# A change to a kernel

A Trainium2 kernel in raw Bass. Each change is traced through the code before it is run; then its result is given, and at the end why.

## The inputs

From the reference program:

~~~python
D_MODEL = 2048
BATCH = 1
SEQ = 512
DEPTH = 1
DEC_BATCH = 8
DEC_SEQ = 8
PAST_LEN = 2048
PAGE_SIZE = 128
ATT_WIDTH = D_MODEL // 2
SSM_WIDTH = D_MODEL - ATT_WIDTH
HEAD_DIM = 128
N_ATT_HEADS = ATT_WIDTH // HEAD_DIM
SSM_GROUP = 16
N_SSM_GROUPS = SSM_WIDTH // SSM_GROUP
SSM_STATE = 64
D_FF = 4 * D_MODEL
Q_BLOCK = 128
ALPHA = (2 * DEPTH) ** 0.25
BETA = (8 * DEPTH) ** -0.25
LN_EPS = 1e-5
N_MOD = 6
IN_COLS = 3 * ATT_WIDTH + N_ATT_HEADS + SSM_WIDTH
SCALE = HEAD_DIM ** -0.5
FORGET_BIAS_LO = 2.0
FORGET_BIAS_HI = 10.0
kernel_name = "fox_s5_parallel_heads_deepnorm_adaln_step"
~~~

The reference program's inputs, by name, type and shape:

~~~text
x_prompt: float32 [1, 512, 2048]
x_sample: float32 [8, 8, 2048]
c_prompt: float32 [1, 2048]
c_sample: float32 [8, 2048]
cache_k: float32 [1, 160, 128, 8, 128]
cache_v: float32 [1, 160, 128, 8, 128]
cache_logf: float32 [1, 160, 128, 8]
state_ssm_re: float32 [1, 8, 64, 64]
state_ssm_im: float32 [1, 8, 64, 64]
page_table: int32 [8, 16]
w_ada: float32 [1, 2048, 12288]
b_ada: float32 [1, 12288]
w_in: float32 [1, 2048, 4104]
b_f: float32 [1, 8]
w_o: float32 [1, 2048, 2048]
a_re: float32 [1, 64, 64]
a_im: float32 [1, 64, 64]
log_dt: float32 [1, 64]
b_re: float32 [1, 64, 64, 16]
b_im: float32 [1, 64, 64, 16]
c_re: float32 [1, 64, 16, 64]
c_im: float32 [1, 64, 16, 64]
d_skip: float32 [1, 64, 16]
w_glu: float32 [1, 64, 16, 32]
b_glu: float32 [1, 64, 32]
ln1_g: float32 [1, 2048]
ln1_b: float32 [1, 2048]
w_up: float32 [1, 2048, 8192]
w_down: float32 [1, 8192, 2048]
ln2_g: float32 [1, 2048]
ln2_b: float32 [1, 2048]
~~~

## The kernel

This version passes the check below. Parts that the changes do not touch are left out, as marked.

~~~python
import math
from contextlib import ExitStack
import concourse.bass as bass
from concourse import mybir
ALU = mybir.AluOpType
ACT = mybir.ActivationFunctionType
AX = mybir.AxisListType
F32 = mybir.dt.float32
F32R = mybir.dt.float32r
I32 = mybir.dt.int32
P = 128
D = 2048
KC = D // P
SEQ = 512
NB = 8
NQ = 8
NS = NB * NQ
NT = SEQ // P
# ... lines 19 to 25 left out
G = 64
GC = 16
NST = 64
T = 8
NCH = SEQ // T
NJ = NCH + NB
GP = G // 2
# ... lines 33 to 48 left out
CW = 512
# ... lines 50 to 61 left out
def program(nc, a, o):
    with ExitStack() as ctx:
        base = 16512
        end = 229368
        def at(name, shape, off, dt=F32):
            n = 4
            for s in shape[1:]:
                n *= s
            assert base + off + n <= end, (name, base + off + n, end)
            return nc.alloc_sbuf_tensor_at(name, shape, dt, offset=base + off)
# ... lines 72 to 88 left out
        def S(name):
            if name in REUSED:
                name = REUSED[name][0]
            if name not in sems:
                sems[name] = ctx.enter_context(nc.semaphore(name))
            return sems[name]
# ... lines 95 to 102 left out
        W0 = 20224
        ident = const("ident", [P, P])
# ... lines 105 to 132 left out
        R0 = X0 + 73728
        ps = [ctx.enter_context(nc.psum_tensor(f"ps{i}", [P, 512], F32)) for i in range(8)]
# ... lines 135 to 172 left out
        def split_act(e, g, gl, first, hid):
# ... lines 174 to 176 left out
            nc.scalar.activation(whi[gl % NW][:, :, :], raw[gl % NR][:, :, :], ACT.Copy).then_inc(S("w_hi"), 1)
        def split_dve(e, g, gl):
            e.wait_ge(S("w_hi"), g + 1)
            nc.vector.tensor_tensor(wlo[gl % NW][:, :, :], raw[gl % NR][:, :, :],
                                    whi[gl % NW][:, :, :].bitcast(F32), ALU.subtract).then_inc(S("w_lo"), 1)
# ... lines 182 to 186 left out
        def pe_chunk(e, c, g0, gl0, kinds, nk, hi, lo, sm, free, after=None, need=None):
# ... lines 188 to 218 left out
        def norm_dve(e, own, name, src, t, wait, rnd=0, dst=None, st=None):
# ... lines 220 to 233 left out
            dst = src[0:r, :] if dst is None else dst
# ... lines 235 to 259 left out
        def turn_keep(e, t):
            for i, (tt, q) in enumerate(GROUPS):
# ... lines 262 to 264 left out
                if t < NT:
                    dst, src = xv[:, 4 * q:4 * q + 4, t * P:t * P + P], ps[4 + i % 2][:, :].rearrange(
                        "p (k n) -> p k n", k=4)
                else:
                    dst, src = xsv[:, 8 * q:8 * q + 8, :], ps[4 + i % 2][:, :].rearrange("p (k n) -> p k n", k=8)
                nc.scalar.activation(dst, src, ACT.Copy).then_inc(S("a_val"), 1)
        def modulate(e, own, j):
# ... lines 272 to 282 left out
            sh = modT[:, ks, 1:1 + NB].unsqueeze(3).to_broadcast(shape)
            own(nc.vector.tensor_tensor(v, v, sc, ALU.mult))
            nc.vector.tensor_tensor(v, v, sh, ALU.add).then_inc(S("m_val"), 1)
            for k in (4 * j + 1, 4 * j + 3):
                e.wait_ge(S("m_hi"), k + j + 1)
                nc.vector.tensor_tensor(xlo[:, k, :], xv[:, k, :], xhi[:, k, :].bitcast(F32),
                                        ALU.subtract).then_inc(S("m_low"), 1)
            e.wait_ge(S("m_hi"), 5 * j + 5)
            nc.vector.tensor_tensor(xsm[:, ks, NS:2 * NS], xsv[:, ks, :], xsm[:, ks, 0:NS].bitcast(F32),
                                    ALU.subtract).then_inc(S("m_low"), 1)
        def modulate_high(e, j):
            for k in range(4 * j, 4 * j + 4):
                e.wait_ge(S("m_val"), k + j + 1)
                nc.scalar.activation(xhi[:, k, :], xv[:, k, :], ACT.Copy).then_inc(S("m_hi"), 1)
            e.wait_ge(S("m_val"), 5 * j + 5)
            ks = slice(4 * j, 4 * j + 4)
            nc.scalar.activation(xsm[:, ks, 0:NS], xsv[:, ks, :], ACT.Copy).then_inc(S("m_hi"), 1)
        def modulate_low(e, k):
            e.wait_ge(S("m_hi"), k + k // 4 + 1)
            nc.gpsimd.tensor_tensor(xlo[:, k, :], xv[:, k, :], xhi[:, k, :].bitcast(F32),
                                    ALU.subtract).then_inc(S("m_lo"), 1)
        def turn_dve(e, own, name, t, shift):
            for i, (tt, q) in enumerate(GROUPS):
# ... lines 306 to 318 left out
                else:
# ... lines 320 to 323 left out
                    sh = modT[:, shift * KC + 8 * q:shift * KC + 8 * q + 8, 1:1 + NB]
# ... lines 325 to 336 left out
        def turn_act(e, name, i):
            e.wait_ge(S(name + "_val"), NGR + i + 1)
            nc.scalar.activation(turn_dst(i, 0), turn_src(i), ACT.Copy).then_inc(S(name + "_hi"), 1)
        def turn_pool(e, name, i):
            e.wait_ge(S(name + "_hi"), i + 1)
            nc.gpsimd.tensor_tensor(turn_dst(i, 1), turn_src(i), turn_dst(i, 0).bitcast(F32),
                                    ALU.subtract).then_inc(S(name + "_lo"), 1)
# ... lines 344 to 394 left out
        def ada_event_pe(e, ev):
            kind, m = ev
            i = gate_index(m)
            if kind == "turn":
                e.wait_ge(S("ada_g"), m + 1)
                e.wait_ge(S("ada_m"), m)
                done = sum(1 for k in range(ADA1, m) if gate_index(k) is not None)
                if done:
                    e.wait_ge(S("gate_row"), done)
# ... lines 404 to 440 left out
        def p_sp(e):
# ... lines 442 to 445 left out
            for i, src in enumerate([qs_d, o["k_sample"][0].rearrange("b q h d -> (b q) (h d)"), us_d]):
# ... lines 447 to 449 left out
            for i, n in enumerate(["a_re", "a_im"]):
                e.dma_start(prmr[:, i, :], a[n][0].rearrange("(gp r) n -> gp (r n)", r=2)).then_inc(S("prm_in"), 16)
            e.dma_start(ldi[:, :], a["log_dt"]).then_inc(S("prm_in"), 16)
            e.dma_start(d32i[:, :], a["d_skip"][0].rearrange("(gp r) c -> gp (r c)", r=2)).then_inc(S("prm_in"), 16)
# ... lines 454 to 459 stand in the diff
            nc.gpsimd.tensor_copy(hsel[:, :, :], ident[0:H, 0:H].unsqueeze(2).to_broadcast([H, H, P])).then_inc(
                S("hsel"), 1)
            ada_ready(e)
            nc.gpsimd.tensor_tensor(eye16[:, :], ident[0:32, 0:16], ident[0:32, 16:32], ALU.add).then_inc(
# ... lines 464 to 474 left out
                            kout[t % 2][:, :]).then_inc(S(f"k_out{t % 2}"), 16)
            e.wait_ge(S("lf_out"), 32)
# ... lines 477 to 482 stand in the diff
            for t in range(NT):
                e.wait_ge(S(f"out{t}"), len(PJ))
            e.wait_ge(S("csum"), len(PJ))
            for i in range(3):
                for b in range(8):
                    mm = nc.tensor.transpose(ps[2 + i][:, b * 64:b * 64 + 64], tok[:, i, b * P:b * P + P],
                                             ident[0:64, 0:64])
# ... lines 490 to 492 left out
            for i in range(2):
                nc.tensor.transpose(ps[0][:, i * 32:i * 32 + 32], prmr[:, i, :], ident[0:GP, 0:GP])
            nc.tensor.matmul(ps[0][:, 64:128], ones[:, :], ldi[:, :], start=True, stop=True)
            nc.tensor.transpose(ps[0][0:32, 256:288], d32i[:, :], ident[0:GP, 0:GP])
            for i in range(2):
                mm = nc.tensor.transpose(ps[0][:, 128 + 8 * i:136 + 8 * i], bgi[:, i, :, :].rearrange("k r e -> k (r e)"),
                                    ident[0:8, 0:8])
# ... lines 500 to 503 left out
            nc.tensor.transpose(ps[5][0:NS, NT * H:NT * H + H], logf[:, SEQ:], ident[0:H, 0:H]).then_inc(S("lfT"), 1)
# ... lines 505 to 526 left out
            def turn(h):
                for i in range(NT):
# ... lines 529 to 532 left out
                    for k in range(i + 1):
                        mm = nc.tensor.transpose(ps[4 + i % 2][:, k * P:k * P + P], pb[h % 2][:, i, k * P:k * P + P],
                                                 ident[:, :])
                    mm.then_inc(S("p_t"), 1)
            def values(h):
# ... lines 538 to 543 stand in the diff
                                          skip_group_check=True)
                mm.then_inc(S("p_acc"), 1)
            scores(0)
            for h in range(H):
# ... lines 548 to 553 stand in the diff
            ada_ready(e)
            for i, dst in enumerate([qTs, kTs]):
                e.wait_ge(S("tokT"), i + 1)
                nc.vector.tensor_scalar(dst[:, :, :], ps[2 + i][:, :].rearrange("p (b n) -> p b n", b=8),
# ... lines 558 to 562 left out
            own(nc.vector.tensor_copy(lfo[:, 0:NT, :], ps[5][:, 0:NT * H].rearrange("p (t h) -> p t h", h=H)))
            nc.vector.tensor_copy(lfo[0:NS, NT, :], ps[5][0:NS, NT * H:NT * H + H]).then_inc(S("lfo"), 1)
            e.wait_ge(S("csum_out0"), 64)
# ... lines 566 to 571 stand in the diff
                    e.wait_ge(S("p_s"), n + 1)
                    d = ps[i][:, i * P:i * P + P]
                    own(nc.vector.tensor_tensor(d, d, diag[:, :], ALU.add))
# ... lines 575 to 577 left out
            for h in range(H):
                if h + 1 < H:
                    maxima(h + 1)
                for i in range(NT):
                    n = 4 * h + i
                    e.wait_ge(S("p_exp"), n + 1)
# ... lines 584 to 596 stand in the diff
                t, hh = n // 2, n % 2
                e.wait_ge(S("kturn"), n + 1)
                if t >= 2:
                    e.wait_ge(S(f"k_out{t % 2}"), 16)
                nc.scalar.activation(kout[t % 2][:, hh * 512:hh * 512 + 512], ps[6 + n % 2][:, :], ACT.Copy).then_inc(
# ... lines 602 to 611 left out
            exps(0)
            for h in range(H):
                if h + 1 < H:
# ... lines 615 to 620 stand in the diff
                    nc.scalar.activation(pT[h % 2][:, 0:i + 1, i * P:i * P + P],
                                         ps[4 + i % 2][:, 0:(i + 1) * P].rearrange("p (k n) -> p k n", n=P),
                                         ACT.Copy).then_inc(S("p_T"), 1)
                e.wait_ge(S("p_acc"), h + 1)
                nc.scalar.activation(qT[:, h, :], ps[6 + h % 2][:, :], ACT.Copy).then_inc(S("p_o"), 1)
        kpad_d = scratch("kpad_d", (G, GC, 15 * GC))
        zs_d = scratch("zs_d", (AW, T, NJ))
# ... lines 628 to 652 stand in the diff
        hs = at("hs", [P, 2, NB, GP], R0 + 47616)
        prm = at("prm", [P, 16, GP], R0 + 51968)
        rt = at("rt", [P, 2, 2, GP], R0 + 54016)
        prmr = at("prmr", [GP, 2, P], R0 + 54528)
        h0 = at("h0", [P, 2, NB, GP], R0 + 56064)
        bgi = at("bgi", [8, 2, 8, GC], R0 + 58112)
        bgT = at("bgT", [P, 2, 8], R0 + 59264)
        d32 = at("d32", [32, GP], R0 + 59776)
        d32i = at("d32i", [GP, 32], R0 + 59904)
        ldi = at("ldi", [1, G], R0 + 60032)
        eye16 = at("eye16", [32, GC], R0 + 60288)
        dT = at("dT", [32, GC], R0 + 60352)
        L16 = at("L16", [P, 2, GP], R0 + 60416)
        h0r = at("h0r", [P, 2, 2, P], R0 + 16384)
        hout = at("hout", [P, 2, 3, P], W0 + 118784)
        zr = at("zr", [P, 8, T, NJ], R0 + 16384)
        NX = GP // 2
        GLN = T * NJ // 2
# ... lines 671 to 679 left out
        def s_sp(e):
            p_done(e)
            for i, n in enumerate(["state_ssm_re", "state_ssm_im"]):
# ... lines 683 to 697 stand in the diff
            e.wait_ge(S("zt"), 1)
            e.dma_start(kpad_d.rearrange("g c w -> (g c) w").rearrange("(p x) w -> p x w", p=P)[:, :, 0:112],
                        zt[:, :, :]).then_inc(S("k_out"), 16)
            e.wait_ge(S("K_ev"), 8)
# ... lines 702 to 709 stand in the diff
                    e.dma_start(zs_d[256 * q:256 * q + 256].rearrange("(g e) t j -> t e g j", e=GC)[t],
                                Z[t * GC:t * GC + GC, 16 * q:16 * q + 16, :]).then_inc(S("z_out"), 16)
            def z_load(q):
# ... lines 713 to 716 left out
            for b in range(8):
# ... lines 718 to 721 left out
                for s in range(T):
                    w = (T - 1 - s) * GC
                    e.dma_start(Mb[b % 3][s * GC:s * GC + GC, :, :],
# ... lines 725 to 740 left out
            for i, n in enumerate(["ssm_re", "ssm_im"]):
                for k in range(2):
                    e.dma_start(o[n + "_sample"][0, 4 * k:4 * k + 4].rearrange("b (gp r) n -> (b gp) (r n)", r=2),
                                hout[:, i, k, :]).then_inc(S("st_out"), 16)
                e.dma_start(o[n + "_prompt"][0, 0].rearrange("(gp r) n -> gp (r n)", r=2),
                            hout[0:GP, i, 2, :]).then_inc(S("st_out"), 16)
# ... lines 747 to 753 left out
        def s_pe(e):
            p_done(e)
            e.wait_ge(S("prm_in"), 160)
            for i in range(2):
# ... lines 758 to 769 stand in the diff
                if b >= 2:
                    e.wait_ge(S("K_ev"), b - 1)
                for q in range(4):
                    gp = 4 * b + q
                    for i in range(2):
                        mm = nc.tensor.matmul(ps[4 + b % 2][0:32, q * P:q * P + P], Kbd[:, i, gp, :],
                                              Y[i][:, gp, 0:T, :], start=i == 0, stop=i == 1)
# ... lines 777 to 779 left out
            def turn(b):
                e.wait_ge(S("X_re"), b + 1)
                e.wait_ge(S("X_im"), b + 1)
                if b >= 2:
                    e.wait_ge(S("X_T"), b - 1)
                for q in range(2):
                    for i in range(2):
                        mm = nc.tensor.transpose(ps[6 + b % 2][:, (2 * q + i) * P:(2 * q + i + 1) * P],
                                                 Xn[b % 2][:, i, q, :, :].rearrange("p s c -> p (s c)"), ident[:, :])
                mm.then_inc(S("X_t"), 1)
            def inputs(b):
# ... lines 791 to 800 left out
                mm.then_inc(S("s_acc"), 1)
# ... lines 802 to 808 left out
            e.wait_ge(S("S_ev"), NX)
# ... lines 810 to 815 left out
            def outputs(b):
# ... lines 817 to 819 left out
                for q in range(4):
                    g = 4 * b + q
                    gp, r = g // 2, g % 2
# ... lines 823 to 846 left out
        def s_pool(e):
            own = owns["pool"]
            p_done(e)
            e.dma_start(pageid[:, :], a["page_table"].rearrange("b (k o) -> (b k) o", o=1)).then_inc(S("pageid"), 16)
            e.dma_start(pages[:, :], a["page_table"].rearrange("(o b) k -> o (b k)", o=1)).then_inc(S("pages_in"), 16)
# ... lines 852 to 874 stand in the diff
        def x_part(e, own, eng, tmp, b, i):
            gs = slice(2 * b, 2 * b + 2)
            sh = [P, 2, T, GC]
            pr, pi = (PR[:, k, gs, :].unsqueeze(3).to_broadcast(sh) for k in (0, 1))
            br, bi = (bb[:, k, gs, :].unsqueeze(2).to_broadcast(sh) for k in (0, 1))
            x = Xn[b % 2][:, i, :, :, :]
            if b:
                e.wait_ge(S(("X_re", "X_im")[i]), b)
            eng.tensor_tensor(x, pr, (br, bi)[i], ALU.mult)
            own(eng.tensor_tensor(tmp[:, :, :, :], pi, (bi, br)[i], ALU.mult))
            return eng.tensor_tensor(x, x, tmp[:, :, :, :], (ALU.subtract, ALU.add)[i])
        def series(own, p, x, inv):
            own(nc.vector.tensor_scalar(p, x, 1.0 / inv[0], None, ALU.mult))
            for c in inv[1:]:
                own(nc.vector.scalar_tensor_tensor(p, p, 1.0 / c, x, ALU.add, ALU.mult))
        def exp_to(own, out, x):
            V = nc.vector
            n, r, q = (Sj[:, j, 0, :] for j in range(3))
            own(V.tensor_scalar(n, x, 1.0 / math.log(2.0), MAGIC, ALU.mult, ALU.add))
            own(V.tensor_scalar(n, n, -MAGIC, None, ALU.add))
            own(V.scalar_tensor_tensor(r, n, -LN1, x, ALU.mult, ALU.add))
            own(V.scalar_tensor_tensor(r, n, -LN2, r, ALU.mult, ALU.add))
            series(own, q, r, [math.factorial(k) for k in (8, 7, 6, 5, 4, 3, 2, 1)])
            own(V.tensor_scalar(n, n, -126.0, 127.0, ALU.max, ALU.min))
            own(V.tensor_scalar(expi[:, :], n, 2.0 ** 23, 127.0 * 2.0 ** 23, ALU.mult, ALU.add))
            own(V.scalar_tensor_tensor(out, q, 1.0, expi[:, :].bitcast(F32), ALU.add, ALU.mult))
        (LDT, ARE, AIM, ARD, ANG, MAG, RED, K0, SIN, COS, DEN, NR_, KRE, KIM, T1, T2) = (
            prm[:, i, :] for i in range(16))
        LR, LI = P9[:, 1, 0, :], P9[:, 1, 1, :]
        V = nc.vector
# ... lines 905 to 911 left out
            nc.vector.tensor_copy(d32[:, :], ps[0][0:32, 256:288]).then_inc(S("prm_ev"), 1)
        def prm_exp(e, own):
            e.wait_ge(S("prm_ev"), 1)
            exp_to(own, LDT, LDT)
            own(V.tensor_tensor(ARD, ARE, LDT, ALU.mult))
            own(V.tensor_tensor(ANG, AIM, LDT, ALU.mult))
            exp_to(own, MAG, ARD)
        def prm_angle(e, own):
            own(V.tensor_scalar(K0, ANG, 1.0 / (2.0 * math.pi), MAGIC, ALU.mult, ALU.add))
            own(V.tensor_scalar(K0, K0, -MAGIC, None, ALU.add))
            own(V.scalar_tensor_tensor(RED, K0, -TP1, ANG, ALU.mult, ALU.add))
            own(V.scalar_tensor_tensor(RED, K0, -TP2, RED, ALU.mult, ALU.add))
            own(V.scalar_tensor_tensor(RED, K0, -TP3, RED, ALU.mult, ALU.add))
            own(V.tensor_scalar(RED, RED, 0.25, None, ALU.mult))
            own(V.tensor_tensor(T1, RED, RED, ALU.mult))
            series(own, SIN, T1, [math.factorial(2 * k + 1) * (-1.0) ** k for k in (4, 3, 2, 1)])
            own(V.scalar_tensor_tensor(SIN, SIN, 1.0, RED, ALU.add, ALU.mult))
            series(own, COS, T1, [-math.factorial(2 * k) * (-1.0) ** k for k in (5, 4, 3, 2, 1)])
            for k in range(2):
                own(V.tensor_scalar(COS, COS, -2.0, 2.0, ALU.mult, ALU.add))
                own(V.tensor_tensor(T1, SIN, SIN, ALU.mult))
                own(V.tensor_tensor(SIN, SIN, COS, ALU.mult))
                own(V.tensor_scalar(COS, T1, 2.0, None, ALU.mult))
            own(V.tensor_scalar(COS, COS, -1.0, 1.0, ALU.mult, ALU.add))
        def prm_gain(e, own):
            own(V.tensor_tensor(DEN, ARE, ARE, ALU.mult))
            own(V.tensor_tensor(T2, AIM, AIM, ALU.mult))
            own(V.tensor_tensor(DEN, DEN, T2, ALU.add))
            own(V.reciprocal(DEN, DEN))
            own(V.memset(P9[:, 0, 0, :], 1.0))
            own(V.memset(P9[:, 0, 1, :], 0.0))
            own(V.tensor_tensor(LR, MAG, COS, ALU.mult))
            own(V.tensor_tensor(LI, MAG, SIN, ALU.mult))
            own(V.tensor_scalar(NR_, LR, -1.0, None, ALU.add))
            own(V.tensor_tensor(KRE, NR_, ARE, ALU.mult))
            own(V.tensor_tensor(T2, LI, AIM, ALU.mult))
            own(V.tensor_tensor(KRE, KRE, T2, ALU.add))
            own(V.tensor_tensor(KRE, KRE, DEN, ALU.mult))
# ... lines 950 to 956 stand in the diff
                V.tensor_tensor(rt[:, 0], P9[:, k - 1], LR.unsqueeze(1).to_broadcast(sh), ALU.mult)
# ... lines 958 to 968 stand in the diff
            e.wait_ge(S("prm_ev"), 2)
# ... lines 970 to 1006 stand in the diff
                x_part(e, own, V, xtmp, b, 0).then_inc(S("X_re"), 1)
            xs(0)
            xs(1)
            for b in range(8):
# ... lines 1011 to 1013 left out
                for q in range(4):
                    gp = 4 * b + q
                    ins = V.scalar_tensor_tensor(Kst[:, gp, 0:GC], eye16[:, :], d32[:, gp:gp + 1],
                                                 Kst[:, gp, 0:GC], ALU.mult, ALU.add)
                ins.then_inc(S("K_ev"), 1)
            for b in range(NX):
                if 1 < b + 1 < NX:
                    xs(b + 1)
                e.wait_ge(S("s_acc"), b + 1)
                V.tensor_copy(Sj[:, :, :, 2 * b:2 * b + 2].rearrange("p j i q -> p q i j"),
                              ps[b % 2][:, 0:4 * NJ].rearrange("p (q i j) -> p q i j", q=2, i=2)).then_inc(
                    S("S_ev"), 1)
            e.wait_ge(S("S_ev"), NX)
            own(V.memset(Hst[:, 0, :, :], 0.0))
            sh = [P, 2, GP]
# ... lines 1029 to 1083 left out
            e.wait_ge(S("X_im"), NX)
            V.tensor_copy(hout[:, :, 0:2, :], ps[0][:, :].rearrange("p (i k n) -> p i k n", i=2, k=2)).then_inc(
                S("h_out"), 1)
            V.tensor_copy(hout[0:GP, :, 2, :], ps[1][0:GP, 0:2 * P].rearrange("p (i n) -> p i n", i=2)).then_inc(
# ... lines 1088 to 1096 left out
        def s_act(e):
            p_done(e)
            for b in range(NX):
                e.wait_ge(S("X_t"), b + 1)
                if b >= 2:
                    e.wait_ge(S("s_acc"), b - 1)
                nc.scalar.activation(XT[b % 2][:, :, :], ps[6 + b % 2][:, :].rearrange("p (q n) -> p q n", q=4),
                                     ACT.Copy).then_inc(S("X_T"), 1)
            e.wait_ge(S("hs"), 1)
            e.wait_ge(S("Hz0"), 1)
            for r in range(2):
                rp = slice(r * 64, r * 64 + 64)
                nc.scalar.activation(Hz[rp, :, 1, r, 0:NCH], Hst[rp, 0:NCH, 1, :].rearrange("p j g -> p g j"),
                                     ACT.Copy).then_inc(S("Hz"), 1)
# ... lines 1111 to 1127 left out
        RING = 12
# ... lines 1129 to 1166 left out
        def cache_pages(e, ns):
            loads = page_list()
            e.wait_ge(S("pages_in"), 16)
            for n in ns:
# ... lines 1171 to 1174 left out
                if k < PAGES:
                    c = b * PAGES + k
                    r = e.value_load(pages[0:1, c:c + 1], min_val=0, max_val=NPOOL - 1)
                    dst, src = pg[n % RING][:, :], a[cache][0][bass.ds(r, 1)].rearrange("o p h d -> (o p) (h d)")
                else:
                    dst, src = pg[n % RING][0:NQ, :], o["v_sample"][0, b].rearrange("q h d -> q (h d)")
                e.dma_start(dst, src).then_inc(S(f"page{n % RING}"), 16)
# ... lines 1182 to 1185 left out
        def d_pool(e):
# ... lines 1187 to 1211 left out
            for b in range(NB):
# ... lines 1213 to 1220 left out
                nc.gpsimd.tensor_tensor(dlo[:, :], draw[:, :], dhi[:, :].bitcast(F32), ALU.subtract).then_inc(
# ... lines 1222 to 1330 left out
        def kt_evac(e, i, odd):
            if i >= 2:
                e.wait_ge(S("s_done"), B("s_done") + i - 1)
            for h in range(odd, H, 2):
# ... lines 1335 to 1337 left out
                else:
                    nc.scalar.activation(KT[i % 2][:, h, :], ps[KTB[h % 4]][:, :], ACT.Copy).then_inc(S("kt_a"), 1)
        def d_act(e):
# ... lines 1341 to 1343 left out
            for i in range(NG):
# ... lines 1345 to 1350 left out
                for half in range(2):
                    nc.scalar.activation(sc[b % 2][:, half, i % KG * 512:i % KG * 512 + 512],
                                         ps[3 + half][:, :], ACT.Copy).then_inc(S("s_cp"), 1)
# ... lines 1354 to 1362 left out
        def d_dve(e):
# ... lines 1364 to 1376 left out
            V.tensor_tensor(pre[:, :, :], offs[:, :].unsqueeze(2).to_broadcast([P, H, PAGE]), pre[:, :, :],
                            ALU.subtract).then_inc(S("D"), 1)
# ... lines 1379 to 1398 left out
            for i in range(NG):
# ... lines 1400 to 1407 left out
                if i % KG == KG - 1:
# ... lines 1409 to 1411 left out
                    V.tensor_tensor(sc[b % 2][:, :, PAST:PAST + NQ],
                                    ps[2][:, 256:272].rearrange("p (a t) -> p a t", a=2),
                                    cm8[:, :].unsqueeze(1).to_broadcast([P, 2, NQ]), ALU.add).then_inc(S("n_ev"), 1)
# ... lines 1415 to 1489 left out
        def f_pool(e):
# ... lines 1491 to 1506 left out
            e.dma_start(grow[:, :], a["ln1_g"].to_broadcast([P, D])).then_inc(S("gb_in"), 16)
            e.dma_start(brow[:, :], a["ln1_b"].to_broadcast([P, D])).then_inc(S("gb_in"), 16)
            for t in range(TILES):
                e.wait_ge(S("x1"), B("x1") + t + 1)
# ... lines 1511 to 1514 left out
            def last_rows():
                e.wait_ge(S("w_used"), UP_END)
                e.dma_start(g2row[0][:, :], gate_prompt(1, slice(0, D))).then_inc(S("last_in"), 16)
                e.dma_start(g2row[1][0:NS, :], gate_sample(1, slice(0, D))).then_inc(S("last_in"), 16)
                e.dma_start(grow2[:, :], a["ln2_g"].to_broadcast([P, D])).then_inc(S("last_in"), 16)
                e.dma_start(brow2[:, :], a["ln2_b"].to_broadcast([P, D])).then_inc(S("last_in"), 16)
# ... lines 1521 to 1523 left out
            for f in range(NF):
                if f == NF - 1:
                    last_rows()
                for i, t in enumerate(RT):
                    e.wait_ge(S("r_hi"), B("r_hi") + 4 * f + i + 1)
                    nc.gpsimd.tensor_tensor(rlo[f % 2][:, t, :], rv[f % 2][:, t, :],
                                            rhi[f % 2][:, t, :].bitcast(F32), ALU.subtract).then_inc(S("r_lo"), 1)
            for t in range(TILES):
# ... lines 1532 to 1535 left out
                dst = (o["y_prompt"][0, t * P:t * P + P] if t < NT else o["y_sample"].rearrange("b q d -> (b q) d"))
                e.dma_start(dst, yt[0:tile_rows(t), t, :]).then_inc(S("out"), 16)
            e.wait_ge(S("out"), 16 * TILES)
        def mix_part(i, lo):
            if i < 4:
                ks = slice(4 * i, 4 * i + 4)
                dst = (xhi, xlo)[lo][:, ks, :]
# ... lines 1543 to 1546 left out
            dst = xsm[:, 8 * i - 32:8 * i - 24, lo * NS:lo * NS + NS]
# ... lines 1548 to 1550 left out
        def mix_high(e, parts):
            for i in parts:
                dst, src = mix_part(i, 0)
                nc.scalar.activation(dst, src, ACT.Copy).then_inc(S("mix_hi"), 1)
        def mix_low(e, eng, parts, done):
            for i in parts:
                e.wait_ge(S("mix_hi"), B("mix_hi") + i + 1)
                dst, src = mix_part(i, 1)
                eng.tensor_tensor(dst, src, mix_part(i, 0)[0].bitcast(F32), ALU.subtract).then_inc(S(done), 1)
# ... lines 1560 to 1562 left out
        def f_act(e):
# ... lines 1564 to 1567 left out
            def evac_o(ch):
# ... lines 1569 to 1572 left out
                nc.scalar.activation(yt[0:NS, NT, n * CW:n * CW + CW], ps[bank(4, c)][64:128, :],
                                     ACT.Copy).then_inc(S("half"), 1)
# ... lines 1575 to 1582 left out
            def evac_f(ch):
                kind, c, g0, ng, x = ch
                e.wait_ge(S("w_used"), g0 + ng)
                if kind == "down":
                    e.wait_ge(S("csm_used"), 4 * x[0] + x[1])
                    nc.scalar.activation(csm[:, :], ps[bank(4, c)][64:128, :], ACT.Copy).then_inc(S("half"), 1)
# ... lines 1589 to 1596 left out
                def high(i):
                    e.wait_ge(S("r_sq"), B("r_sq") + 4 * f + i + 1)
                    nc.scalar.activation(rhi[f % 2][:, RT[i], :], rv[f % 2][:, RT[i], :],
                                         ACT.Copy).then_inc(S("r_hi"), 1)
                relu(RT[0])
                nc.scalar.activation(csu[:, :], ps[bank(4, c)][64:128, :], ACT.Copy).then_inc(S("half"), 1)
# ... lines 1603 to 1609 left out
            def split_f(g):
                if g in TURN_AT:
                    f = TURN_AT[g]
                    e.wait_ge(S("rs_T"), f + 1)
                    nc.scalar.activation(rsm[f % 2][:, :, 0:NS], ps[bank(0, up_chunk(f))][:, 0:4 * NS].rearrange(
                        "p (k n) -> p k n", k=4), ACT.Copy).then_inc(S("rs_hi"), 1)
# ... lines 1616 to 1659 left out
        def f_dve(e):
# ... lines 1661 to 1688 left out
            for t in range(TILES):
# ... lines 1690 to 1693 left out
                V.tensor_tensor(y, y, brow[0:r, :], ALU.add).then_inc(S("x1"), 1)
                def ready():
                    e.wait_ge(S("x1"), B("x1") + t + 1)
# ... lines 1697 to 1752 left out
            def split_f(g):
                if g in TURN_AT:
                    f = TURN_AT[g]
                    e.wait_ge(S("rs_hi"), f + 1)
                    V.tensor_tensor(rsm[f % 2][:, :, NS:], ps[bank(0, up_chunk(f))][:, 0:4 * NS].rearrange(
                        "p (k n) -> p k n", k=4), rsm[f % 2][:, :, 0:NS].bitcast(F32), ALU.subtract).then_inc(
# ... lines 1759 to 1810 left out
        def _(e):
# ... lines 1812 to 1848 left out
            nc.gpsimd.tensor_tensor(wfl[:, :, 0:H], wfr[:, :, :], wfh[:, :, 0:H].bitcast(F32),
                                    ALU.subtract).then_inc(S("wf"), 1)
# ... lines 1851 to 1854 left out
            for c, (kind, col, half) in enumerate(PJ):
                hs = slice(half * CW, half * CW + CW)
                e.wait_ge(S("csum"), c + 1)
                dst = {"q": qs_d, "u": us_d, "k": o["k_sample"][0].rearrange("b q h d -> (b q) (h d)"),
                       "v": o["v_sample"][0].rearrange("b q h d -> (b q) (h d)")}[kind]
                e.dma_start(dst[:, hs], csum[c % 2][:, :]).then_inc(S(f"csum_out{c % 2}"), 16)
# ... lines 1861 to 1878 left out
        def evac(c, t, eng, kind, half):
            src = ps[bank(t, c)]
            if kind in "qk":
                dst = (qT if kind == "q" else kT)[:, half * 4 + t, :]
            elif kind == "u":
                dst = ust[:, t, :, :]
                src = src[:, :].rearrange("p (j s) -> p s j", s=T)
            else:
                dst = vtok[:, t, half * CW:half * CW + CW]
# ... lines 1888 to 1896 left out
        def _(e):
# ... lines 1898 to 1901 left out
            for n in range(ADA1):
# ... lines 1903 to 1905 left out
                nc.scalar.activation(gpart[n % 2][:, :], ps[n % 2][:, :], ACT.Copy).then_inc(S("ada_g"), 1)
# ... lines 1907 to 1918 left out
            nc.scalar.activation(fcum[:, :], fcum[:, :], ACT.Exp, scale=-1.0).then_inc(S("lf_e"), 1)
# ... lines 1920 to 1923 left out
            for g in range(NGT + LAG):
                if g >= 6 and (g - 6) % 4 == 0:
                    n = ADA1 + (g - 6) // 4
                    e.wait_ge(S("ada_used"), NGC * (n + 1))
                    nc.scalar.activation(gpart[n % 2][:, :], ps[5 + n % 2][:, :], ACT.Copy).then_inc(S("ada_g"), 1)
                if g >= NGC + LAG - 1 and (g - LAG + 1) % NGC == 0:
# ... lines 1930 to 1934 left out
                    nc.scalar.activation(csum[c % 2][:, :], ps[bank(4, c)][64:128, :], ACT.Copy).then_inc(S("half"), 1)
# ... lines 1936 to 2084 left out
    arrays, ins, outs = {}, {}, {}
# ... lines 2086 to 2088 left out
        ins[name] = nc.dram_tensor(f"in_{name}", x.shape, mybir.dt.from_np(x.dtype), kind="ExternalInput").ap()
# ... lines 2090 to 2094 left out
~~~

## The check

Each version is built for the chip and then run in the instruction-level simulator with its race detector on. The run must end, and the outputs must be finite and agree with the reference within bounds. A version can fail by a data race, a semaphore race, a deadlock, NaN or inf, wrong values, a read of memory that it has not written, or a refusal by the build. The simulator fills memory that was never written with NaN and refuses most reads of bytes that still belong to an earlier tile.

## Change 1, to the kernel above

~~~diff
--- before.py
+++ after.py
@@ -454,6 +454,15 @@
             for i in range(2):
                 e.dma_start(bgi[:, i, :, :], a["b_glu"][0][:, i * GC:(i + 1) * GC].rearrange(
                     "(k r) e -> k r e", k=8)).then_inc(S("prm_in"), 16)
+            for i, n in enumerate(["c_re", "c_im"]):
+                for k in range(4):
+                    for r in range(2):
+                        e.dma_start(craw[:, i, k, r * 64:r * 64 + 64],
+                                    a[n][0].rearrange("(gp r) c n -> r gp c n", r=2)[r, 8 * k:8 * k + 8]).then_inc(
+                            S("c_raw"), 16)
+            for i, n in enumerate(["b_re", "b_im"]):
+                e.dma_start(bt[:, i, :, :], a[n][0].rearrange("(gp r) n c -> (r n) gp c", r=2)).then_inc(
+                    S("bt_in"), 16)
         def p_pool(e):
             own = owns["pool"]
             e.wait_ge(S("w_used"), NGT)
@@ -477,6 +486,33 @@
             e.wait_ge(S("usb_out"), 128)
             e.wait_ge(S("k_out0"), 32)
             e.wait_ge(S("k_out1"), 32)
+            e.wait_ge(S("bt_in"), 32)
+            e.wait_ge(S("gain"), 1)
+            sh = [P, GP, GC]
+            kr, ki = (prm[:, i, :].unsqueeze(2).to_broadcast(sh) for i in (12, 13))
+            for (dst, x1, x2, op) in ((0, 0, 1, ALU.subtract), (1, 1, 0, ALU.add)):
+                own(nc.gpsimd.tensor_tensor(bb[:, dst], kr, bt[:, x1], ALU.mult))
+                own(nc.gpsimd.tensor_tensor(bbt[:, :, :], ki, bt[:, x2], ALU.mult))
+                ins = nc.gpsimd.tensor_tensor(bb[:, dst], bb[:, dst], bbt[:, :, :], op)
+                if dst == 0:
+                    own(ins)
+            ins.then_inc(S("bb"), 1)
+            e.wait_ge(S("bb"), 1)
+            e.wait_ge(S("powers"), 1)
+            e.wait_ge(S("cc"), 2)
+            for i in range(2):
+                done = ("Y_re", "Y_im")[i]
+                for k in range(2):
+                    gs = slice(GH * k, GH * k + GH)
+                    sh = [P, GH, T + 1, GC]
+                    pr, pi = (P9[:, :, x, gs].rearrange("p t g -> p g t").unsqueeze(3).to_broadcast(sh)
+                              for x in (0, 1))
+                    cr, ci = (cc[:, x, gs, :].unsqueeze(2).to_broadcast(sh) for x in (0, 1))
+                    y = Y[i][:, gs, :, :]
+                    nc.gpsimd.tensor_tensor(y, (cr, ci)[i], pr, ALU.mult)
+                    own(nc.gpsimd.tensor_tensor(ytmp[:, :, :, :], (ci, cr)[i], pi, ALU.mult))
+                    nc.gpsimd.tensor_tensor(y, y, ytmp[:, :, :, :], (ALU.add, ALU.subtract)[i]).then_inc(S(done), 1)
+                    e.wait_ge(S(done), k + 1)
         def p_pe(e):
             e.wait_ge(S("tok_in"), 64)
             ada_ready(e)
@@ -538,6 +574,8 @@
                 e.wait_ge(S("p_T"), 4 * h + 4)
                 if h >= 2:
                     e.wait_ge(S("p_o"), h - 1)
+                else:
+                    e.wait_ge(S("cc"), h + 1)
                 for k in range(NT):
                     mm = nc.tensor.matmul(ps[6 + h % 2][:, k * P:SEQ], vtok[:, k, h * DH:h * DH + DH],
                                           pT[h % 2][:, k, k * P:SEQ], start=k == 0, stop=k == NT - 1,
@@ -548,6 +586,12 @@
                 if h + 1 < H:
                     scores(h + 1)
                 turn(h)
+                if h == 0:
+                    e.wait_ge(S("c_raw"), 256)
+                    for i in range(2):
+                        for k in range(4):
+                            mm = nc.tensor.transpose(ps[6 + i][:, k * P:k * P + P], craw[:, i, k, :], ident[:, :])
+                        mm.then_inc(S("c_T"), 1)
                 values(h)
         def p_dve(e):
             own = owns["dve"]
@@ -566,6 +610,8 @@
             e.wait_ge(S("csum_out1"), 64)
             e.wait_ge(S("ust_out"), 128)
             prm_rows(e)
+            prm_exp(e, own)
+            prm_angle(e, own)
             def maxima(h):
                 for i in range(NT):
                     n = 4 * h + i
@@ -584,13 +630,9 @@
                     own(nc.vector.reciprocal(prc[:, n:n + 1], psum_[:, n:n + 1]))
                     w = pb[h % 2][:, i, 0:(i + 1) * P]
                     nc.vector.tensor_scalar(w, w, prc[:, n:n + 1], None, ALU.mult).then_inc(S("p_n"), 1)
+                if h == 0:
+                    prm_gain(e, own)
                 if h == 1:
-                    prm_exp(e, own)
-                if h == 2:
-                    prm_angle(e, own)
-                if h == 3:
-                    prm_gain(e, own)
-                if h == 4:
                     prm_powers(e, own)
         def p_act(e):
             for n in range(2 * NT):
@@ -615,6 +657,11 @@
                     exps(h + 1)
                 if h >= 2:
                     e.wait_ge(S("p_acc"), h - 1)
+                if h == 1:
+                    for i in range(2):
+                        e.wait_ge(S("c_T"), i + 1)
+                        nc.scalar.activation(cc[:, i], ps[6 + i][:, :].rearrange("p (g c) -> p g c", g=GP), ACT.Copy,
+                                             scale=(1.0, -1.0)[i]).then_inc(S("cc"), 1)
                 for i in range(NT):
                     n = 4 * h + i
                     e.wait_ge(S("p_t"), n + 1)
@@ -628,25 +675,26 @@
         GH = GP // 2
         Y = [at(f"Y{i}", [P, GP, T + 1, GC], W0 + 18432 * i) for i in range(2)]
         Sj = at("Sj", [P, NJ, 2, GP], W0 + 36864)
-        ytmp = [at(f"ytmp{i}", [P, GH, T + 1, GC], W0 + 36864 + 9216 * i) for i in range(2)]
+        ytmp = at("ytmp", [P, GH, T + 1, GC], W0 + 36864)
+        bbt = at("bbt", [P, GP, GC], W0 + 119296)
         expi = at("expi", [P, GP], W0 + 36864 + 8192, I32)
         Z = at("Z", [P, G, NJ], W0 + 36864)
         Hz = at("Hz", [P, GP, 2, 2, NJ], W0 + 55296)
-        craw = at("craw", [P, 2, 4, P], W0 + 55296)
+        craw = at("craw", [P, 2, 4, P], W0 + 36864)
         Kst = at("Kst", [32, GP, T * GC], W0 + 59392)
         Kbd = at("Kbd", [P, 2, GP, 32], W0 + 75776)
         zt = at("zt", [P, 8, 112], W0 + 83968)
         U = at("U", [P, G, NJ], W0 + 92160)
-        Xn = [at(f"Xn{i}", [P, 2, 2, T, GC], W0 + 110592 + 2048 * i) for i in range(2)]
-        XT = [at(f"XT{i}", [P, 4, P], W0 + 114688 + 2048 * i) for i in range(2)]
-        xtmp = at("xtmp", [P, 2, T, GC], W0 + 118784)
-        xtmp2 = at("xtmp2", [P, 2, T, GC], W0 + 119808)
+        Xn = [at(f"Xn{i}", [P, 2, 2, T, GC], W0 + 55296 + 2048 * i) for i in range(2)]
+        XT = [at(f"XT{i}", [P, 4, P], W0 + 87552 + 2048 * i) for i in range(2)]
+        xtmp = at("xtmp", [P, 2, T, GC], W0 + 121344)
+        xtmp2 = at("xtmp2", [P, 2, T, GC], W0 + 119296)
         wbd = at("wbd", [P, 8, 2, P], W0 + 110592)
         zg = at("zg", [P, 8, T * NJ], W0 + 92160)
         Hst = at("Hst", [P, NCH + 1, 2, GP], R0 + 16384)
-        bb = at("bb", [P, 2, GP, GC], R0 + 33280)
-        bt = at("bt", [P, 2, GP, GC], R0 + 37376)
-        cc = at("cc", [P, 2, GP, GC], R0 + 41472)
+        bb = at("bb", [P, 2, GP, GC], W0 + 111104)
+        bt = at("bt", [P, 2, GP, GC], W0 + 40960)
+        cc = at("cc", [P, 2, GP, GC], W0 + 115200)
         Mb = [at(f"Mb{i}", [P, 8, P], R0 + 33280 + 4096 * i) for i in range(3)]
         P9 = at("P9", [P, T + 1, 2, GP], R0 + 49664)
         PR = at("PR", [P, 2, GP, T], R0 + 45568)
@@ -683,15 +731,6 @@
                 for k in range(2):
                     e.dma_start(h0r[:, i, k, :], a[n][0, 4 * k:4 * k + 4].rearrange(
                         "b (gp r) n -> (b gp) (r n)", r=2)).then_inc(S("prm_in"), 16)
-            for i, n in enumerate(["b_re", "b_im"]):
-                e.dma_start(bt[:, i, :, :], a[n][0].rearrange("(gp r) n c -> (r n) gp c", r=2)).then_inc(
-                    S("bt_in"), 16)
-            for i, n in enumerate(["c_re", "c_im"]):
-                for k in range(4):
-                    for r in range(2):
-                        e.dma_start(craw[:, i, k, r * 64:r * 64 + 64],
-                                    a[n][0].rearrange("(gp r) c n -> r gp c n", r=2)[r, 8 * k:8 * k + 8]).then_inc(
-                            S("c_raw"), 16)
             for s in range(T):
                 e.dma_start(U[s * GC:s * GC + GC, :, :], u_d.rearrange("(g c) s j -> s c g j", c=GC)[s]).then_inc(
                     S("U_in"), 16)
@@ -702,8 +741,6 @@
             e.dma_start(kpad_d.rearrange("(gp r) c w -> (r c) gp w", r=2)[:, :, 112:240], Kst[:, :, :]).then_inc(
                 S("k_out"), 16)
             e.wait_ge(S("k_out"), 32)
-            e.wait_ge(S("X_re"), NX)
-            e.wait_ge(S("X_im"), NX)
             def z_store(q):
                 e.wait_ge(S("gelu"), 4 * q + 4)
                 for t in range(T):
@@ -758,12 +795,7 @@
                 for k in range(2):
                     mm = nc.tensor.transpose(ps[1][:, (2 * i + k) * P:(2 * i + k + 1) * P], h0r[:, i, k, :], ident[:, :])
             mm.then_inc(S("prm_T"), 1)
-            e.wait_ge(S("c_raw"), 256)
-            for i in range(2):
-                for k in range(4):
-                    mm = nc.tensor.transpose(ps[2 + i][:, k * P:k * P + P], craw[:, i, k, :], ident[:, :])
-            mm.then_inc(S("c_T"), 1)
-            e.wait_ge(S("Y_re"), 1)
+            e.wait_ge(S("Y_re"), 2)
             e.wait_ge(S("Y_im"), 2)
             e.wait_ge(S("Kbd"), 1)
             for b in range(8):
@@ -852,23 +884,14 @@
             nc.gpsimd.memset(zt[:, :, :], 0.0).then_inc(S("zt"), 1)
             nc.gpsimd.memset(Kbd[:, :, :, :], 0.0).then_inc(S("Kbd0"), 1)
             e.wait_ge(S("s_prm"), 1)
-            e.wait_ge(S("cc"), 1)
-            for k in range(2):
-                gs = slice(GH * k, GH * k + GH)
-                sh = [P, GH, T + 1, GC]
-                pr, pi = (P9[:, :, i, gs].rearrange("p t g -> p g t").unsqueeze(3).to_broadcast(sh) for i in (0, 1))
-                cr, ci = (cc[:, i, gs, :].unsqueeze(2).to_broadcast(sh) for i in (0, 1))
-                nc.gpsimd.tensor_tensor(Y[1][:, gs, :, :], ci, pr, ALU.mult)
-                own(nc.gpsimd.tensor_tensor(ytmp[1][:, :, :, :], cr, pi, ALU.mult))
-                nc.gpsimd.tensor_tensor(Y[1][:, gs, :, :], Y[1][:, gs, :, :], ytmp[1][:, :, :, :],
-                                        ALU.subtract).then_inc(S("Y_im"), 1)
-                e.wait_ge(S("Y_im"), k + 1)
             for b in range(NX):
                 if b >= 2:
                     e.wait_ge(S("X_t"), b - 1)
                 x_part(e, own, nc.gpsimd, xtmp2, b, 1).then_inc(S("X_im"), 1)
             e.wait_ge(S("K_acc"), 8)
             e.wait_ge(S("k_out"), 32)
+            e.wait_ge(S("X_t"), NX)
+            e.wait_ge(S("s_acc"), NX)
             nc.gpsimd.memset(Hz[:, :, :, :, :], 0.0).then_inc(S("Hz0"), 1)
             e.wait_ge(S("s_acc"), NX)
             nc.gpsimd.memset(wbd[:, :, :, :], 0.0).then_inc(S("wbd0"), 1)
@@ -950,7 +973,8 @@
             own(V.tensor_tensor(KIM, LI, ARE, ALU.mult))
             own(V.tensor_tensor(T2, NR_, AIM, ALU.mult))
             own(V.tensor_tensor(KIM, KIM, T2, ALU.subtract))
-            own(V.tensor_tensor(KIM, KIM, DEN, ALU.mult))
+            V.tensor_tensor(KIM, KIM, DEN, ALU.mult).then_inc(S("gain"), 1)
+            e.wait_ge(S("gain"), 1)
         def prm_powers(e, own):
             for k in range(2, T + 1):
                 sh = [P, 2, GP]
@@ -958,11 +982,11 @@
                 own(V.tensor_tensor(rt[:, 1], P9[:, k - 1], LI.unsqueeze(1).to_broadcast(sh), ALU.mult))
                 V.tensor_tensor(P9[:, k, 0], rt[:, 0, 0], rt[:, 1, 1], ALU.subtract)
                 own(V.tensor_tensor(P9[:, k, 1], rt[:, 0, 1], rt[:, 1, 0], ALU.add))
+            V.tensor_copy(rt[:, 0, 0, 0:1], P9[:, T, 0, 0:1]).then_inc(S("powers"), 1)
         def s_dve(e):
             own = owns["dve"]
             p_done(e)
             V = nc.vector
-            KRE, KIM = prm[:, 12, :], prm[:, 13, :]
             e.wait_ge(S("prm_T"), 2)
             nc.vector.tensor_copy(h0[:, :, :, :].rearrange("p i b g -> p (i b g)"), ps[1][:, :]).then_inc(
                 S("prm_ev"), 1)
@@ -970,37 +994,12 @@
             for s in range(T):
                 ins = V.tensor_copy(PR[:, :, :, s], P9[:, T - 1 - s])
             own(ins)
-            e.wait_ge(S("bt_in"), 32)
-            sh = [P, GP, GC]
-            kr, ki = (x.unsqueeze(2).to_broadcast(sh) for x in (KRE, KIM))
-            t512 = Sj[:, 0:8, :, :].rearrange("p a b c -> p (a b c)").rearrange("p (g c) -> p g c", g=GP)
-            for (dst, x1, x2, op) in ((0, 0, 1, ALU.subtract), (1, 1, 0, ALU.add)):
-                own(V.tensor_tensor(bb[:, dst], kr, bt[:, x1], ALU.mult))
-                own(V.tensor_tensor(t512, ki, bt[:, x2], ALU.mult))
-                own(V.tensor_tensor(bb[:, dst], bb[:, dst], t512, op))
-            e.wait_ge(S("c_T"), 1)
-            own(V.tensor_copy(cc[:, 0], ps[2][:, :].rearrange("p (g c) -> p g c", g=GP)))
-            V.tensor_scalar(cc[:, 1], ps[3][:, :].rearrange("p (g c) -> p g c", g=GP), -1.0, None, ALU.mult).then_inc(
-                S("cc"), 1)
-            e.wait_ge(S("cc"), 1)
+            e.wait_ge(S("bb"), 1)
             e.wait_ge(S("Kbd0"), 1)
             for r in range(2):
                 ins = V.tensor_copy(Kbd[r * 64:r * 64 + 64, :, :, r * GC:r * GC + GC], bb[r * 64:r * 64 + 64])
             ins.then_inc(S("Kbd"), 1)
             V.tensor_copy(dT[:, 0:1], d32[:, 0:1]).then_inc(S("s_prm"), 1)
-            for k in range(2):
-                gs = slice(GH * k, GH * k + GH)
-                sh = [P, GH, T + 1, GC]
-                pr, pi = (P9[:, :, i, gs].rearrange("p t g -> p g t").unsqueeze(3).to_broadcast(sh) for i in (0, 1))
-                cr, ci = (cc[:, i, gs, :].unsqueeze(2).to_broadcast(sh) for i in (0, 1))
-                V.tensor_tensor(Y[0][:, gs, :, :], cr, pr, ALU.mult)
-                own(V.tensor_tensor(ytmp[0][:, :, :, :], ci, pi, ALU.mult))
-                ins = V.tensor_tensor(Y[0][:, gs, :, :], Y[0][:, gs, :, :], ytmp[0][:, :, :, :], ALU.add)
-                if k == 0:
-                    own(ins)
-            ins.then_inc(S("Y_re"), 1)
-            e.wait_ge(S("Y_re"), 1)
-            e.wait_ge(S("Y_im"), 2)
             def xs(b):
                 if b >= 2:
                     e.wait_ge(S("X_t"), b - 1)
~~~

### Trace

1. Hunks in order:
 - p_sp gains 16 `craw` loads (`c_raw` to 256) and 2 `bt` loads (`bt_in` to 32).
 - p_pool gains the `bb` products and both Y halves. It uses `bbt`, the single `ytmp`, and semaphores `gain`, `bb`, `powers`, `cc`, `Y_re`, `Y_im`.
 - values(h) gains a `cc` wait for h = 0, 1.
 - PE at h == 0 gains eight transposes of `craw` into ps[6] and ps[7] (`c_T`).
 - p_dve runs `prm_exp` and `prm_angle` before the heads, `prm_gain` at h == 0, `prm_powers` at h == 1.
 - p_act at h == 1 gains two copies ps[6+i] to `cc`.
 - The layout makes `ytmp` a single buffer, moves `craw`, `Xn`, `XT`, `xtmp`, `xtmp2`, `bb`, `bt`, `cc`, and adds `bbt`.
 - s_sp, s_pe, s_pool and s_dve lose the moved work. `gain` and `powers` are new signals.

2. Layout, in bytes from W0.
 - Y0 is 0..18432 and Y1 is 18432..36864.
 - Sj starts at 36864: 72·2·32·4 = 18432, to 55296.
 - `ytmp` is 16·9·16·4 = 9216, so 36864..46080.
 - `craw` is 2·4·128·4 = 4096, so 36864..40960.
 - `bt` is 40960..45056, and `expi` is 45056..45184.
 - `bb` is 111104..115200, `cc` 115200..119296, `bbt` 119296..121344, and `xtmp` 121344..122368.
 - Thus `craw` ends where `bt` starts, and `bt` ends where `expi` starts. The front of Sj, however, lies under `craw`.

3. Who uses the front of Sj while `craw` is live? `exp_to` is unchanged: `n, r, q = (Sj[:, j, 0, :] for j in range(3))`. One j step is 2·32·4 = 256 bytes. So n is 36864..36992, r is 37120..37248 and q is 37376..37504. In `craw`, n is `craw[:, 0, 0, 0:32]`, r is `craw[:, 0, 0, 64:96]` and q is `craw[:, 0, 1, 0:32]`. The vector engine writes all 128 partitions of these bytes. The three scratch rows and the DMA destination are therefore the same bytes.

4. Is the DMA ordered with those writes? The loads are `e.dma_start(craw[:, i, k, r * 64:r * 64 + 64], ...).then_inc(S("c_raw"), 16)`. The printed wait on `c_raw` is PE's `e.wait_ge(S("c_raw"), 256)` at h == 0. On DVE, `prm_exp` starts with `e.wait_ge(S("prm_ev"), 1)`, a signal from the copy of the parameter rows in ps[0]. That follows the `prm_in` transfers, not `c_raw`. The `prm_in` transfers are issued earlier on the same queue. The Trainium skill's DMA page says completion is not FIFO per issuing engine and that only the full semaphore count shows all data landed, and the `prm_in` transfers are the earlier ones, so no queue order helps here. The printed DVE waits right before `prm_rows` (`csum_out0`, `csum_out1`, `ust_out`) name other transfers.

5. Could the order run the other way, DVE first and then DMA? The printed tail of p_sp goes from the `bgi` loads straight to the `craw` loads, with no wait between. The start of p_sp is left out. A wait there on anything after `prm_exp` is impossible, since `prm_exp` depends on the later `prm_in` loads of the same stream. Neither direction is ordered: the DMA's write and DVE's first `V.tensor_scalar(n, x, ...)` are an unordered write pair. Before the change `craw` was at 55296 and loaded in s_sp after `p_done(e)`, clear of this scratch. If the DMA landed first, the exponent would overwrite C coefficients before PE transposes them.

6. Does PE's read make it worse? The transposes follow turn(0), which transposes `pb` normalised by DVE after `prm_exp`, so the read itself falls later than the scratch writes. The damage is the step 4 pair.

7. The `cc` chain, run by hand.
 - PE, h = 0: scores(1), turn(0), transposes (`c_T` = 2), then values(0): `e.wait_ge(S("p_T"), 4)` and the new `e.wait_ge(S("cc"), 1)`. Only after that does `p_acc` become 1.
 - ACT, h = 0: exps(1), four copies raising `p_T` to 4, then `e.wait_ge(S("p_acc"), h + 1)`, that is `p_acc` >= 1, then the qT copy.
 - The `cc` copies sit under `if h == 1:` in the next trip.
 - ACT waits for values(0), and values(0) waits for `cc`, which ACT signals one trip later. Nothing printed increments `cc` elsewhere, so this is a cycle on every schedule.

8. Does anything avoid that cycle? The `else:` branch covers h = 0 and h = 1 with counts 1 and 2, and the ACT wait is at the `for h` body level, so it runs at h = 0. It stands. In program time it comes after DVE's `prm_exp`, which runs before `maxima` and the head loop that feed turn(0).

9. Pool products. `bt_in` 32 and `gain` 1 precede the reads of `bt` and prm rows 12, 13. `gain` rides on the last KIM multiply, and every earlier KRE step is under `own`. The `bbt` reuse and the second `bb` row follow `own(ins)`. All operands are SBUF, so GpSimd may take them. No hazard here.

10. Y on Pool writes `ytmp` over `craw`, `bt` and `expi`. `cc` >= 2 follows the PE reads; `bt` is consumed under `bb` 1; `gain` follows the last use of `expi`. Y is written after `powers`, which follows the awaited P9 writes. The first product has no own wait, but the next instruction's `own` precedes the add and its wait covers both products. No cross-partition read arises.

11. PSUM 6 and 7. The earlier `kout` copies on ACT precede the exps there, and turn(0) depends on exps(0) through DVE, so the transposes come after those reads. The copy for `cc` reads PSUM and writes SBUF on ScalarE, with scale ±1, which is legal.

12. s phase. `Xn` at 55296..59392 and `XT` at 87552..91648 now share Hz's range or lie between `zt` (83968..87552) and U (92160). The Hz memset gained `X_t` and `s_acc` waits for NX. `xtmp2` shares `bbt`, finished before `bb`. s_pe waits `Y_re` 2, matching Pool's two increments. The removed `X_re`/`X_im` waits in s_sp guarded Mb over the old `bb` at R0+33280; `bb` has moved off, so that guard is no longer needed for it.

13. Weighing. Two faults stand. The scratch of `exp_to` overlaps the in-flight `craw` load with no ordering, whatever the timing, and is reached before the first head. The `cc`/`p_acc` cycle is also certain but is reached only at values(0). With the race detector on, the unordered write pair should be reported first, with the hang the close alternative.

Verdict before the run: it fails with a data race (chance of passing: 2 in 100).

### Result

The version failed with a data race.

~~~text
RaceCondition: Single-core race (core 0)
WRITE(Sj_124) without proper synchronization with prior op WRITE(craw_130) that updates c_raw to 16, but this WRITE only waited on c_raw >= 0. The prior op is SDMA packets on HWDGE queue of SP (qSPDynamicHW) engines 0,1,2,3,4,5,6,7 (#278 on engine 0).
Prior Instruction I-789 :  SP DMACopy out=[dt.float32@craw_130_set:[[1024, 128], [1, 1], [1, 64]]] in=[dt.float32@in_c_re_set:[[2048, 8], [64, 16], [1, 64]]] queue=qSPDynamicHW mode=Copy oob_is_err=True cce_op=AluOpType.bypass single_packet=False ant_dge_precooked=False  update:S[c_raw]+=16
Current Instruction I-26010 : DVE TensorScalarPtr wait:S[prm_ev]>=1 out=[dt.float32@Sj_124_set:[[4608, 128], [1, 32]]] in=[dt.float32@prm_153_set:[[512, 128], [1, 32]], 1.4426950408889634, 12582912] op0=AluOpType.mult reverse0=False op1=AluOpType.add reverse1=False apply_transpose=False is_tensor_scalar_addr=False is_scalar_tensor_tensor=False is_tensor_tensor_scan=False negate_second_output=False  update:S[dve_own]++1
~~~

## Trying a fix

Steps 3 to 5 found it: I-26010 writes `Sj_124` after only `prm_ev`, unordered with I-789's `craw_130` write that raises `c_raw`. The scratch rows must leave the DMA destinations. Step 7's `cc`/`p_acc` cycle also holds, so the copies must precede ACT's first `p_acc` wait.

~~~diff
--- before.py
+++ after.py
@@ -658,9 +658,4 @@
                 if h >= 2:
                     e.wait_ge(S("p_acc"), h - 1)
-                if h == 1:
-                    for i in range(2):
-                        e.wait_ge(S("c_T"), i + 1)
-                        nc.scalar.activation(cc[:, i], ps[6 + i][:, :].rearrange("p (g c) -> p g c", g=GP), ACT.Copy,
-                                             scale=(1.0, -1.0)[i]).then_inc(S("cc"), 1)
                 for i in range(NT):
                     n = 4 * h + i
@@ -669,4 +664,9 @@
                                          ps[4 + i % 2][:, 0:(i + 1) * P].rearrange("p (k n) -> p k n", n=P),
                                          ACT.Copy).then_inc(S("p_T"), 1)
+                if h == 0:
+                    for i in range(2):
+                        e.wait_ge(S("c_T"), i + 1)
+                        nc.scalar.activation(cc[:, i], ps[6 + i][:, :].rearrange("p (g c) -> p g c", g=GP), ACT.Copy,
+                                             scale=(1.0, -1.0)[i]).then_inc(S("cc"), 1)
                 e.wait_ge(S("p_acc"), h + 1)
                 nc.scalar.activation(qT[:, h, :], ps[6 + h % 2][:, :], ACT.Copy).then_inc(S("p_o"), 1)
@@ -913,5 +913,5 @@
         def exp_to(own, out, x):
             V = nc.vector
-            n, r, q = (Sj[:, j, 0, :] for j in range(3))
+            n, r, q = (Sj[:, j, 0, :] for j in range(33, 36))
             own(V.tensor_scalar(n, x, 1.0 / math.log(2.0), MAGIC, ALU.mult, ALU.add))
             own(V.tensor_scalar(n, n, -MAGIC, None, ALU.add))
~~~

Rows 33 to 35 span bytes 45312 to 45952 from W0: past `craw`, `bt` and `expi`, and inside `ytmp`, which Pool writes only after `gain` and `powers`. The `cc` copies now follow head 0's four `p_T` signals and precede the `p_acc` wait, so values(0) can start. The remaining risk is an attention-phase tensor in left-out lines under the moved buffers or Y; a pass is somewhat more likely than not. Chance of passing: 64 in 100.

The patched version passed the check.

The run confirms that the race is gone and that head 0 gets past the `cc`/`p_acc` cycle; no chip ran it. The patch cures both and gives up no part of the change. The two repairs were not tested apart. "after only `prm_ev`" is true of the instruction's own wait: DVE had also waited on `csum_out0`, `csum_out1` and `ust_out`, none of which covers `craw`. "must leave" names one cure: scratch use after PE's reads would be another.

## Why change 1 failed

The deciding rule, which the message applies, is that a write over a DMA's destination has to be ordered behind that load's completion, or the load behind the write. Before the change `craw` sat at `W0 + 55296` and was loaded in s_sp after `p_done(e)`, so these bytes did not meet.

The second fault has its own rule: a wait is never met when its only increment stands later in a stream that is itself held by what the wait guards.

A chip would be harmed too (not run): if the load lands first, the scratch overwrites C coefficients before PE transposes them. The Trainium skill's DMA page makes only the full completion count proof of landing.

The trace in hindsight. The forecast of a data race was right, and steps 3 and 4 decided it. The result also settles step 5's doubt about an ordering in the left-out start of p_sp: there is none. Step 4's link from `prm_ev` back to `prm_in` rests partly on left-out lines.

Steps 7 and 8 named a second fault, which follows from the printed waits. It was never run by itself, since the race stopped the version first; the patched version moves the `cc` copies before head 0's `p_acc` wait and passes.

To carry over. When a load is moved earlier and its buffer re-placed, compare the new byte range with scratch taken as a view of another tensor, here the exponential's rows in `Sj`, and look for an order between the two. Either the last use of the scratch comes before the load is issued, or the scratch is written after the load is known complete, as by a wait on its full semaphore count, and after the last read of what it brought. A wait on the count alone would still let the scratch overwrite data that PE has yet to read.
